# A change to a kernel

A Trainium2 kernel in raw Bass. Each change is traced through the code before it is run; then its result is given, and at the end why.

## The inputs

From the reference program:

~~~python
D_MODEL = 1024
BATCH = 1
SEQ = 256
DEPTH = 2
DEC_BATCH = 8
DEC_SEQ = 8
PAST_LEN = 256
PAGE_SIZE = 128
MIX_W = D_MODEL // 2
HG_DK = 128
HG_HEADS = MIX_W // HG_DK
HG_DV = MIX_W // HG_HEADS
HG_CHUNK = 64
NSA_HD = 64
NSA_HEADS = MIX_W // NSA_HD
NSA_KV_HEADS = 2
NSA_GROUP = NSA_HEADS // NSA_KV_HEADS
KV_W = NSA_KV_HEADS * NSA_HD
CMP_BLOCK = 32
CMP_STRIDE = 16
SLC_BLOCK = 64
TOP_N = 16
WINDOW = 512
WIN_QBLOCK = 128
SLC_QBLOCK = 64
ROPE_THETA = 500000.0
ROPE_DIM = NSA_HD // 4
D_FF = ((8 * D_MODEL // 3) + 127) // 128 * 128
CONV_W = 3
N_BRANCH = 2
NORM_EPS = 1e-6
NEG_INF = -1e30
LB_FLOOR = 1e-30
FORCE_SCORE = 1e9
IN_SIZES = (MIX_W, MIX_W, MIX_W, MIX_W, MIX_W, KV_W, KV_W, KV_W, KV_W, KV_W, KV_W, 3 * NSA_HEADS, N_BRANCH * D_MODEL)
kernel_name = 'hgrn2_nsa_convffn_hybrid_step'
~~~

The reference program's inputs, by name, type and shape:

~~~text
x_prompt: float32 [1, 256, 1024]
x_sample: float32 [8, 8, 1024]
cache_cmp_kv: float32 [2, 20, 128, 2, 2, 64]
cache_slc_kv: float32 [2, 20, 128, 2, 2, 64]
cache_win_kv: float32 [2, 8, 256, 2, 2, 64]
state_hgrn: float32 [2, 8, 4, 128, 128]
state_conv: float32 [2, 8, 2, 2816]
page_table: int32 [8, 2]
norm_mix: float32 [2, 1024]
w_in: float32 [2, 1024, 5400]
hg_lower: float32 [2, 512]
hg_norm: float32 [2, 128]
cmp_pe: float32 [2, 2, 32, 64]
cmp_w1: float32 [2, 2, 32, 64, 64]
cmp_w2: float32 [2, 2, 64, 64]
w_branch: float32 [2, 2, 512, 1024]
w_out: float32 [2, 1024, 1024]
norm_ffn: float32 [2, 1024]
w_gate_up: float32 [2, 1024, 5632]
conv_w: float32 [2, 3, 2816]
conv_b: float32 [2, 2816]
w_down: float32 [2, 2816, 1024]
norm_final: float32 [1024]
~~~

## The kernel

This version passes the check below. Parts that the changes do not touch are left out, as marked.

~~~python
from contextlib import ExitStack
import concourse.bass as bass
from concourse import mybir
F32 = mybir.dt.float32
I32 = mybir.dt.int32
ALU = mybir.AluOpType
ACT = mybir.ActivationFunctionType
AX = mybir.AxisListType
P = 128
D, DEPTH, SEQ, NSEQ, STEPS, PAST = 1024, 2, 256, 8, 8, 256
PAGE, NPAGE, POOLN = 128, 2, 20
MIX, HH, HD = 512, 4, 128
NH, KVH, GRP, ND = 8, 2, 4, 64
KD = D // P
SMP = NSEQ * STEPS
T = SEQ + SMP
DFF = 2816
NJ = DFF // P
JPB = 2
NCB = 15
NCS = NSEQ + 1
CHUNK = 64
NEG = -1e30
EPS = 1e-6
SCALE = ND ** -0.5
DIN = 5400
C_HQ, C_HF, C_HI, C_HG, C_NQ, C_KC, C_KS, C_GT, C_MG = 0, 512, 1024, 1536, 2048, 2560, 2816, 3328, 3352
TM = [P, P, SMP]
LEVELS = [0, 1, 2, 4, 8, 16, 32]
SLOT = 4096
NSLOT = 4
MGB = 6
DOWN = [[6, 6, 5, 5], [8, 8, 6]]
BLOCKS = (["par", "cmp", "w_kvc", "w_kvn", "w_nq", "w_hf", "w_hq", "w_cmp", "w_hi", "w_hg", "kv0", "kv1", "mg0", "mg1",
           "st0", "st1", "br0", "mg2", "br1", "mg3", "wo0", "wo1"] + [f"ff{n}" for n in range(NJ // JPB)]
          + [f"dn{mh}_{n}" for mh in range(2) for n in range(len(DOWN[mh]))])
NBLK = len(BLOCKS)
assert NBLK % NSLOT == 0
BNO = {b: n for n, b in enumerate(BLOCKS)}
DMAS = {b: 1 for b in BLOCKS}
DMAS.update(par=7, cmp=2 * NSEQ, w_kvc=2, w_cmp=4, kv0=4 * NPAGE + 4, kv1=4 * NPAGE + 4, st0=2, st1=2, br0=3,
            br1=3)
for _n in range(4):
    DMAS[f"mg{_n}"] = 2
for _n in range(NJ // JPB):
    DMAS[f"ff{_n}"] = 2
SLOT_TOTAL = [16 * sum(DMAS[b] for b in BLOCKS[s::NSLOT]) for s in range(NSLOT)]
LANDED = {b: 16 * sum(DMAS[c] for c in BLOCKS[n % NSLOT:n + 1:NSLOT]) for b, n in BNO.items()}
LAST_USE = {"par": "cst", "w_kvc": "kvc2", "w_kvn": "kvn2", "w_nq": "nq3", "w_hf": "hf3",
            "w_hq": "hq3", "w_cmp": "vc2", "w_hi": "hi2", "kv0": "ov5", "kv1": "ov7", "w_hg": "hg3"}
LAST_USE.update({f"mg{n}": f"mgb{2 * n + 1}" for n in range(4)})
LAST_USE.update({f"{b}{n}": f"{u}{4 * n + 3}" for b, u in (("br", "brb"), ("wo", "wo")) for n in range(2)})
LAST_USE.update({f"ff{n}": f"u{JPB * n + JPB - 1}" for n in range(NJ // JPB)})
LAST_USE.update({f"dn{mh}_{len(DOWN[mh]) - 1}": f"dn{mh}_3" for mh in range(2)})
UNITS = [(i, g) for i in range(2) for g in range(KVH)]
def mm_plan():
    out = [(f"kvc{i}", "A") for i in range(3)] + [(f"kvn{i}", "A") for i in range(3)]
    out += [(f"nq{m}", "A") for m in range(4)] + [(f"hf{h}", "A") for h in range(HH)]
    out += [(f"hq{h}", "V") for h in range(HH)] + [(f"hi{i}", "A") for i in range(3)]
    out += [(f"hg{h}", "V") for h in range(HH)]
    for m in range(KD):
        out += [(f"mga{m}", "A"), (f"mgb{m}", "A")]
    out += [(f"wo{m}", "V") for m in range(KD)]
    for j in range(NJ):
        out += [(f"g{j}", "A"), (f"u{j}", "V")]
    return out + [(f"dn0_{m}", "V") for m in range(4)]
# ... lines 67 to 94 left out
def level_plan(k):
    return [(f"lv{k}", "V")] + ([(f"lvs{k}", "V")] if LEVELS[k] < STEPS else [])
MM_PLAN, AX_PLAN = mm_plan(), ax_plan()
class Banks:
    def __init__(self, plan, banks, full, emptied):
        self.no = {name: n for n, (name, _) in enumerate(plan)}
        self.plan, self.banks, self.full, self.emptied = plan, banks, full, emptied
    def bank(self, name):
        return self.banks[self.no[name] % len(self.banks)]
    def filled(self, name):
        return self.full, self.no[name] + 1
    def emptied_at(self, name):
        n = self.no[name]
        who = self.plan[n][1]
        return self.emptied[who], sum(1 for _, e in self.plan[:n + 1] if e == who)
    def vacant(self, name):
        n = self.no[name] - len(self.banks)
        return self.emptied_at(self.plan[n][0]) if n >= 0 else None
class Steps:
    def __init__(self, eng):
        self.eng, self.count, self.last = eng, {}, None
    def up(self, sem):
        self.count[sem.name] = self.count.get(sem.name, 0) + 1
        self.last = (sem, self.count[sem.name])
        return sem, 1
    def settled(self):
        return self.last
CONST = {}
# ... lines 123 to 128 left out
NCONST = _at
def hybrid_step(nc, x_prompt, x_sample, cache_cmp, cache_slc, cache_win, state_hgrn, state_conv, page_table, norm_mix,
# ... lines 131 to 134 left out
    with ctx:
        def sb(name, cols, dt=F32):
            return ctx.enter_context(nc.sbuf_tensor(name, [P, cols], dt))
        def sem(name):
            return ctx.enter_context(nc.semaphore(name))
        ring = sb("ring", NSLOT * SLOT)
        xT = sb("xT", KD * T)[:, :].rearrange("p (k t) -> p k t", k=KD)
        hT = sb("hT", KD * T)[:, :].rearrange("p (k t) -> p k t", k=KD)
        cst_all = sb("consts", NCONST)
        mixb = sb("mixb", 14592)
        attb = sb("attb", 4608)
        kvb = sb("kvb", 2 * 4 * PAST)
        kvT = kvb[:, :].rearrange("p (w b t) -> p w b t", w=2, b=4)
        qT = sb("qT", 4 * T)[:, :].rearrange("p (m t) -> p m t", m=4)
        qS = sb("qS", NSEQ * GRP * STEPS)[:, :].rearrange("p (b r s) -> p b r s", b=NSEQ, r=GRP)
        ctok = sb("ctok", 3 * 256)[:, :].rearrange("p (i c) -> p i c", i=3)
        stok = sb("stok", 3 * 512)[:, :].rearrange("p (i c) -> p i c", i=3)
        ktn = sb("ktn", 2 * T)[:, :].rearrange("p (w t) -> p w t", w=2)
        vc = sb("vc", NCS * 2 * ND)[:, :].rearrange("p (s g d) -> p s g d", s=NCS, g=2)
        kcT = sb("kcT", NCS * NCB)[:, :].rearrange("p (s n) -> p s n", s=NCS)
        oN = sb("oN", 4 * T)[:, :].rearrange("p (m t) -> p m t", m=4)
        gts = sb("gts", 3 * 24)[:, :].rearrange("p (i c) -> p i c", i=3)
        gsel = sb("gsel", 12)[:, :].rearrange("p (h c) -> p h c", h=2)
        gtmp = sb("gtmp", 24)
        prm = sb("prm", 160)
        cstT = sb("cstT", NJ * 16)[:, :].rearrange("p (j c) -> p j c", j=NJ)
        glast = kvb[:, 512:512 + NJ * 18].rearrange("p (j c) -> p j c", j=NJ)
# ... lines 162 to 164 left out
        rs = kvb[:, 0:T]
# ... lines 166 to 174 left out
        def con(name, rows=P):
            a, b = CONST[name]
            return cst_all[0:rows, a:b]
        ident, ones = con("ident"), con("ones")
        def part(buf, at, cols):
            return buf[:, at:at + cols]
        def heads(at):
            return part(mixb, at, HH * T).rearrange("p (h t) -> p h t", h=HH)
# ... lines 183 to 191 left out
        sP = part(mixb, 11520, 4 * 512).rearrange("p (c h v) -> p c h v", c=4, h=HH)
        vX = part(mixb, 13568, NSEQ * P).rearrange("p (b v) -> p b v", b=NSEQ)
        sq = part(mixb, 0, KD * T).rearrange("p (k t) -> p k t", k=KD)
        act = part(mixb, 0, NJ * T).rearrange("p (j t) -> p j t", j=NJ)
        xin = part(mixb, 4096, 3 * D).rearrange("p (i c) -> p i c", i=3)
        yout = part(mixb, 4096, 3 * D).rearrange("p (i c) -> p i c", i=3)
        cmpT = attb[:, :].rearrange("p (v g s t) -> p v g s t", v=2, g=2, s=NCS)
# ... lines 199 to 210 left out
        GX = SEQ + 2 + NSEQ * (STEPS + 2)
        gext = [part(attb, GX * n, GX) for n in range(2)]
        cvt = [part(attb, 680 + T * n, T) for n in range(2)]
        cvo = part(attb, 1320, DFF)
        S1 = CHUNK
        def slot(b):
            s = BNO[b] % NSLOT
            return ring[:, s * SLOT:(s + 1) * SLOT]
        def kt_of(b, n, width):
            return slot(b)[:, 0:n * width].rearrange("p (k c) -> p k c", k=n)
        mmb = [ctx.enter_context(nc.psum_tensor(f"mm{n}", [P, 512], F32)) for n in range(4)]
        axb = [ctx.enter_context(nc.psum_tensor(f"ax{n}", [P, 512], F32)) for n in range(4)]
        landed = [sem(f"ring_landed{s}") for s in range(NSLOT)]
        arrived, cleared = sem("arrived"), sem("cleared")
        spare = sem("spare")
        consts_in, copied = sem("consts_in"), sem("window_copied")
        first = {}
        def lsem(name):
            s = sem(name)
            first.setdefault("range", []).append(s)
            return s
        down_read = lsem("down_block_read")
        stored = lsem("outputs_stored")
        state_stored = [lsem("state_stored0"), lsem("state_stored1")]
        mm_full, mm_act, mm_dve = lsem("mm_full"), lsem("mm_emptied_by_act"), lsem("mm_emptied_by_dve")
        ax_full, ax_act, ax_dve = lsem("ax_full"), lsem("ax_emptied_by_act"), lsem("ax_emptied_by_dve")
        dve_step, act_step, pool_step = lsem("dve_step"), lsem("act_step"), lsem("pool_step")
        squares_dve, squares_act, rs_ready, h_ready = (lsem("squares_dve"), lsem("squares_act"), lsem("rs_ready"),
                                                       lsem("h_ready"))
        x_ready = lsem("x_ready")
# ... lines 241 to 253 left out
        pre_ready, tap_ready, conv_ready, gelu_ready, act_ready = (lsem("prefix_ready"), lsem("tap_ready"),
                                                                   lsem("conv_ready"), lsem("gelu_ready"),
                                                                   lsem("act_ready"))
        glast_ready, cvo_ready, xin_in, y_ready = lsem("glast_ready"), lsem("cvo_ready"), lsem("x_in"), lsem("y_ready")
        reset = first["range"]
        nums = sorted(s.num for s in reset)
        assert nums == list(range(nums[0], nums[0] + len(nums)))
        MM = Banks(MM_PLAN, mmb, mm_full, {"A": mm_act, "V": mm_dve})
        AXR = Banks(AX_PLAN, axb, ax_full, {"A": ax_act, "V": ax_dve})
        NSTORE_LAYER = 2 + 3 + 3 + 1 + 2
        def landed_at(b, l):
            return landed[BNO[b] % NSLOT], l * SLOT_TOTAL[BNO[b] % NSLOT] + LANDED[b]
        def depart(eng, l):
            eng.sem_inc(arrived, 1)
            eng.wait_ge(cleared, l + 1)
        block = ctx.enter_context(nc.Block())
        @block.sync
        def _(sp):
            def ld(b, out, in_):
                sp.dma_start(out, in_).then_inc(landed[BNO[b] % NSLOT], 16)
            def page(n, lay):
                pg = sp.value_load(pages[0:1, n:n + 1], min_val=0, max_val=POOLN - 1)
                return lay * POOLN + pg
            def lay1(x, lay):
                return x[bass.DynSlice(lay, 1)] if not isinstance(lay, int) else x[lay:lay + 1]
            def load(b, lay):
# ... lines 280 to 338 left out
                else:
# ... lines 340 to 345 left out
                    if b == "w_kvc":
                        ld(b, v[:, :, 256:280], lay1(w, lay)[:, :, C_GT:C_GT + 24].rearrange(
                            "o (k p) c -> p (o k) c", p=P))
            def store(out, in_, s=stored):
                sp.dma_start(out, in_).then_inc(s, 16)
            def flat3(x, lay):
                return lay1(x, lay).rearrange("o b s v g d -> (o b s) (v g d)")
            def stores_before(b, lay):
# ... lines 354 to 358 left out
                                "o (a t) v g d -> (o a) (t v g d)", a=8)).then_inc(copied, 16)
                if b == "w_hi":
                    sp.wait_ge(mm_act, 3)
                    store(lay1(cmp_p, lay).rearrange("o b (p a) v g d -> (o b p) a (v g d)", a=2), ctok[:, 0:2, :])
                    store(flat3(cmp_s, lay), ctok[0:SMP, 2, :])
                    sp.wait_ge(k_roped, 3)
                    for w, (op, os) in enumerate(((slc_p, slc_s), (win_p, None))):
                        store(lay1(op, lay).rearrange("o b (i p) v g d -> (o b p) i (v g d)", p=P),
                              stok[:, 0:2, 256 * w:256 * w + 256])
                        if os is not None:
                            store(flat3(os, lay), stok[0:SMP, 2, 256 * w:256 * w + 256])
                    store(lay1(win_s, lay)[:, :, PAST - STEPS:PAST].rearrange("o b s v g d -> (o b) s (v g d)"),
                          stok[0:SMP, 2, 256:512])
                if b == BLOCKS[-1]:
                    sp.wait_ge(cvo_ready, 6)
                    store(lay1(cv_p, lay).rearrange("o b w c -> (o b w) c"), cvo[0:2, :])
                    store(lay1(cv_s, lay).rearrange("o b w c -> (o b w) c"), cvo[2:18, :])
                if b == "st0":
                    sp.wait_ge(s_ready, 4)
                    store(lay1(hg_p, lay).rearrange("o b h p v -> p (o b h) v"), sP[:, 3])
                if b in ("st0", "st1"):
                    n = int(b[2])
                    v = slot(b)[:, 0:2048].rearrange("p (h b v) -> p h b v", h=2, b=NSEQ)
                    for h in range(2):
                        sp.wait_ge(sn_ready, 2 * n + h + 1)
                        store(lay1(hg_s, lay)[:, :, 2 * n + h].rearrange("o b p v -> p (o b) v"), v[:, h],
                              state_stored[n])
# ... lines 386 to 395 left out
            def clear(l):
                sp.wait_ge(arrived, 4 * (l + 1))
                sp.sem_inc(spare, 1)
                sp.sem_clear(range(nums[0], nums[-1] + 1))
                sp.sem_inc(cleared, 1)
            def layer(lay, last):
                for n, b in enumerate(BLOCKS):
                    stores_before(b, lay)
                    if n + NSLOT < NBLK or not last:
                        if b == "cmp":
                            sp.wait_ge(rows_ready, NSEQ)
                        elif b in LAST_USE:
                            R = MM if LAST_USE[b] in MM.no else AXR
                            sp.wait_ge(*R.filled(LAST_USE[b]))
                        elif b.startswith("dn"):
                            sp.wait_ge(down_read, [c for c in BLOCKS if c[:2] == "dn" and c not in LAST_USE].index(b) + 1)
                        load(BLOCKS[(n + NSLOT) % NBLK], lay + (n + NSLOT) // NBLK)
                sp.wait_ge(stored, 16 * NSTORE)
                clear(lay + 1)
            NSTORE = 2 + 2 + 1 + 1 + 1 + 2
            clear(0)
            with sp.Fori(0, DEPTH - 1) as lay:
                layer(lay, False)
            layer(DEPTH - 1, True)
            sp.wait_ge(y_ready, 1)
            store(y_p.rearrange("b (i p) c -> p (b i) c", p=P), yout[:, 0:2, :])
            store(y_s.rearrange("b s c -> (b s) c"), yout[0:SMP, 2, :])
            sp.wait_ge(stored, 32)
            sp.wait_ge(copied, 16 * DEPTH * NSEQ)
        @block.tensor
        def _(pe):
            def begin(R, name):
                w = R.vacant(name)
                if w:
                    pe.wait_ge(*w)
                return R.bank(name)
            def mm(out, lhsT, rhs, start, stop):
                return nc.tensor.matmul(out, lhsT, rhs, start=start, stop=stop)
            def tr(out, in_):
                return nc.tensor.transpose(out, in_, ident[0:in_.shape[0], 0:in_.shape[0]])
# ... lines 436 to 448 left out
            def norm(name, l_sq):
                bank = begin(AXR, name)
                for k in range(KD):
                    if k == 0:
                        pe.wait_ge(squares_dve, l_sq)
                    if k == 4:
                        pe.wait_ge(squares_act, l_sq)
                    last = mm(bank[:, 0:T], ones, sq[:, k, :], k == 0, k == KD - 1)
                last.then_inc(ax_full, 1)
            def feature_tile(name, w, cols, need_h=None):
                bank = begin(MM, name)
                for k in range(KD):
                    if need_h is not None:
                        pe.wait_ge(h_ready, need_h + k + 1)
                    last = mm(bank[:, 0:T], cols(w, k), hT[:, k, :], k == 0, k == KD - 1)
                last.then_inc(mm_full, 1)
            def plain(w, c0):
                return lambda v, k: v[:, k, c0:c0 + P]
            def hgrn_values(i, l):
                if i == 0:
                    pe.wait_ge(*landed_at("w_hi", l))
                w = kt_of("w_hi", KD, 512)
                bank = begin(MM, f"hi{i}")
                for k in range(KD):
                    last = mm(bank[0:TM[i], :], hT[:, k, P * i:P * i + TM[i]], w[:, k, :], k == 0, k == KD - 1)
                last.then_inc(mm_full, 1)
            def out_gate(h, l):
                if h == 0:
                    pe.wait_ge(*landed_at("w_hg", l))
                w = kt_of("w_hg", KD, 512)
                feature_tile(f"hg{h}", w, plain(w, P * h))
            def merge_gates(m, l):
                mg = f"mg{m // 2}"
                if m % 2 == 0:
                    pe.wait_ge(*landed_at(mg, l))
                w = kt_of(mg, KD, 512)
                feature_tile(f"mga{m}", w, plain(w, P * (m % 2)))
                feature_tile(f"mgb{m}", w, plain(w, 256 + P * (m % 2)))
# ... lines 487 to 583 left out
            def layer(l):
# ... lines 585 to 788 left out
                for m in range(KD):
                    if m % 4 == 0:
                        pe.wait_ge(*landed_at(f"wo{m // 4}", l))
                    w = kt_of(f"wo{m // 4}", KD, 512)
                    bank = begin(MM, f"wo{m}")
                    for k in range(KD):
                        if m == 0:
                            pe.wait_ge(merged_ready, k + 1)
                        last = mm(bank[:, 0:T], w[:, k, P * (m % 4):P * (m % 4) + P], merged[:, k, :], k == 0, k == KD - 1)
                    last.then_inc(mm_full, 1)
                norm("norm2", 2)
                for j in range(NJ):
                    b = f"ff{j // JPB}"
                    if j % JPB == 0:
                        pe.wait_ge(*landed_at(b, l))
                    w = kt_of(b, KD, 512)
                    feature_tile(f"g{j}", w, plain(w, P * (j % JPB)), KD if j == 0 else None)
                    feature_tile(f"u{j}", w, plain(w, 256 + P * (j % JPB)))
                for mh, R in ((0, MM), (1, AXR)):
                    if mh == 1:
                        pe.wait_ge(glast_ready, 1)
                        for n in range(6):
                            bank = begin(AXR, f"cv{n}")
                            for y in range(4 if n < 5 else 2):
                                last = tr(bank[0:18, P * y:P * y + P], glast[:, 4 * n + y, :])
                            last.then_inc(ax_full, 1)
                    k = 0
                    for n, kn in enumerate(DOWN[mh]):
                        b = f"dn{mh}_{n}"
                        pe.wait_ge(*landed_at(b, l))
                        w = kt_of(b, kn, 512)
                        for kk in range(kn):
                            for m in range(4):
                                bank = begin(R, f"dn{mh}_{m}") if k == 0 else R.bank(f"dn{mh}_{m}")
                                if mh == 0 and m == 0:
                                    pe.wait_ge(act_ready, k + 1)
                                last = mm(bank[:, 0:T], w[:, kk, P * m:P * m + P], act[:, k, :], k == 0, k == NJ - 1)
                                if k == NJ - 1:
                                    last.then_inc(R.full, 1)
                            k += 1
                        if k < NJ:
                            last.then_inc(down_read, 1)
                pe.wait_ge(x_ready, 2 * KD)
            with pe.Fori(0, DEPTH) as l:
                layer(l)
# ... lines 834 to 853 left out
        def _(sc):
            def A(out, in_, f, **kw):
                return nc.scalar.activation(out, in_, f, **kw)
# ... lines 857 to 860 left out
            def norm(st, src_wait, n, bank):
                if src_wait:
                    sc.wait_ge(*src_wait)
                A(sq[:, 4:8, :], xT[:, 4:8, :], ACT.Square).then_inc(*st.up(squares_act))
                sc.wait_ge(*bank[1])
                A(rs[:, 0:T], bank[0][:, 0:T], ACT.Ln, bias=epsb[:, 0:1], scale=1.0 / D).then_inc(*st.up(ax_act))
                sc.wait_ge(*st.settled())
                A(rs[:, 0:T], rs[:, 0:T], ACT.Exp, scale=-0.5).then_inc(*st.up(rs_ready))
            def layer(l):
                st = Steps(sc)
                AB, MB = AXR.bank, MM.bank
                def take(R, name):
                    sc.wait_ge(*R.filled(name))
                    return R.bank(name)
# ... lines 875 to 917 left out
                def hgrn_values(i):
                    bank = take(MM, f"hi{i}")
                    A(vH[0:TM[i], i, :], bank[0:TM[i], :], ACT.Copy).then_inc(*st.up(mm_act))
                def out_gate(h):
                    bank = take(MM, f"hg{h}")
                    A(gH[:, h, :], bank[:, 0:T], ACT.Sigmoid).then_inc(*st.up(sig_ready))
                def merge_gates(m):
                    for dst, name in ((merged[:, m, :], f"mga{m}"), (mgs[:, m % MGB, :], f"mgb{m}")):
                        bank = take(MM, name)
                        if m >= MGB and name[2] == "b":
                            sc.wait_ge(merged_ready, m - MGB + 1)
                        A(dst, bank[:, 0:T], ACT.Sigmoid).then_inc(*st.up(mm_act))
# ... lines 930 to 965 left out
                for hb in range(2):
# ... lines 967 to 970 left out
                    for g in range(KVH):
# ... lines 972 to 987 left out
                        A(snewT[0:SMP, 0:2, :].rearrange("p x c -> p (x c)"), bank[0:SMP, 0:256], ACT.Copy)
                        A(snewT[0:NCB, 2, :], bank[0:NCB, 256:384], ACT.Copy).then_inc(*st.up(ax_act))
                sc.wait_ge(kl_ready, len(LEVELS) + 1)
                for h in range(HH):
                    sc.wait_ge(*AXR.emptied_at(f"oo{h}"))
                    A(sqH[:, h, :], oS[:, h, :], ACT.Square).then_inc(*st.up(sqo_ready))
                merge_gates(4)
                for h in range(HH):
                    bank = take(AXR, f"on{h}")
                    A(rsH[:, h, :], bank[:, 0:T], ACT.Ln, bias=epsb[:, 0:1], scale=1.0 / HD).then_inc(*st.up(ax_act))
                sc.wait_ge(*st.settled())
                A(rsH[:, :, :], rsH[:, :, :], ACT.Exp, scale=-0.5).then_inc(*st.up(rso_ready))
                for m in range(5, KD):
                    merge_gates(m)
                norm(st, (x_ready, KD), 2, (AB("norm2"), AXR.filled("norm2")))
                for j in range(NJ):
                    bank = take(MM, f"g{j}")
                    gx, cv = gext[j % 2], cvt[j % 2]
                    if j == 0:
                        sc.wait_ge(pre_ready, 1)
                    if j >= 2:
                        sc.wait_ge(conv_ready, j - 1)
                        sc.wait_ge(pre_ready, j + 1)
                        sc.wait_ge(act_ready, j - 1)
                    A(gx[:, 2:2 + SEQ], bank[:, 0:SEQ], ACT.Copy)
                    A(gx[:, 2 + SEQ:GX].rearrange("p (b s) -> p b s", b=NSEQ)[:, :, 2:2 + STEPS],
                      bank[:, SEQ:T].rearrange("p (b s) -> p b s", b=NSEQ), ACT.Copy)
                    A(cv, bank[:, 0:T], ACT.Identity, bias=prm[:, 17 + j:18 + j],
                      scale=prm[:, 39 + 2 * NJ + j:40 + 2 * NJ + j]).then_inc(*st.up(mm_act))
                    sc.wait_ge(conv_ready, j + 1)
                    A(cv, cv, ACT.Gelu_apprx_tanh).then_inc(*st.up(gelu_ready))
                sc.wait_ge(*st.settled())
            with sc.Fori(0, DEPTH) as l:
                layer(l)
                depart(sc, l + 1)
            norm(Steps(sc), None, 1, (axb[0], (ax_full, 1)))
        @block.vector
        def _(ve):
            V = nc.vector
# ... lines 1027 to 1035 left out
            def link(ins):
                ins.then_inc(*st.up(dve_step))
                ve.wait_ge(*st.settled())
# ... lines 1039 to 1054 left out
            def make_h(st, n, gain):
                ve.wait_ge(rs_ready, n)
                for k in range(KD):
                    V.scalar_tensor_tensor(hT[:, k, :], xT[:, k, :], gain[:, k:k + 1], rs[:, 0:T], ALU.mult,
                                           ALU.mult).then_inc(*st.up(h_ready))
            def layer(l):
                st = Steps(ve)
                def link(ins):
                    ins.then_inc(*st.up(dve_step))
                    ve.wait_ge(*st.settled())
                def take(R, name):
                    ve.wait_ge(*R.filled(name))
                    return R.bank(name)
# ... lines 1068 to 1143 left out
                def normalise(n, cols):
                    link(V.tensor_scalar(sm[:, cols], sm[:, cols], 1e-30, None, ALU.max))
                    link(V.reciprocal(sm[:, cols], sm[:, cols]))
                def out_gate(h):
                    ve.wait_ge(sig_ready, 2 * HH + h + 1)
                    V.tensor_tensor(gH[:, h, :], MM.bank(f"hg{h}")[:, 0:T], gH[:, h, :], ALU.mult).then_inc(
                        *st.up(mul_ready))
                    ve.wait_ge(*st.settled())
                    ve.sem_inc(*st.up(mm_dve))
# ... lines 1153 to 1304 left out
                for m in range(KD):
                    ve.wait_ge(mm_act, 17 + 2 * m + 2)
                    for buf, name in ((merged[:, m, :], f"bra{m}"), (mgs[:, m % MGB, :], f"brb{m}")):
                        bank = take(AXR, name)
                        V.tensor_tensor(buf, bank[:, 0:T], buf, ALU.mult).then_inc(*st.up(ax_dve))
                for m in range(KD):
                    bank = take(MM, f"wo{m}")
                    V.tensor_tensor(xT[:, m, :], xT[:, m, :], bank[:, 0:T], ALU.add).then_inc(*st.up(x_ready))
                    ve.wait_ge(*st.settled())
                    ve.sem_inc(*st.up(mm_dve))
                V.tensor_tensor(sq[:, 0:4, :], xT[:, 0:4, :], xT[:, 0:4, :], ALU.mult).then_inc(*st.up(squares_dve))
                make_h(st, 2, prm[:, 8:16])
                for j in range(NJ):
                    gx, cv = gext[j % 2], cvt[j % 2]
                    ve.wait_ge(mm_act, 33 + j + 1)
                    ve.wait_ge(pre_ready, j + 1)
                    gs3 = gx[:, 2 + SEQ:GX].rearrange("p (b s) -> p b s", b=NSEQ)
# ... lines 1322 to 1330 left out
                    last.then_inc(*st.up(conv_ready))
                    ve.wait_ge(gelu_ready, j + 1)
                    bank = take(MM, f"u{j}")
                    V.tensor_tensor(act[:, j, :], cv, bank[:, 0:T], ALU.mult).then_inc(*st.up(act_ready))
                    ve.wait_ge(*st.settled())
                    ve.sem_inc(*st.up(mm_dve))
                for m in range(4):
                    bank = take(MM, f"dn0_{m}")
                    V.tensor_tensor(xT[:, m, :], xT[:, m, :], bank[:, 0:T], ALU.add).then_inc(*st.up(x_ready))
                for n in range(6):
                    bank = take(AXR, f"cv{n}")
                    w = P * (4 if n < 5 else 2)
                    V.tensor_copy(cvo[0:18, 512 * n:512 * n + w], bank[0:18, 0:w]).then_inc(*st.up(cvo_ready))
                    ve.wait_ge(*st.settled())
                    ve.sem_inc(*st.up(ax_dve))
                for m in range(4):
                    bank = take(AXR, f"dn1_{m}")
                    V.tensor_tensor(xT[:, 4 + m, :], xT[:, 4 + m, :], bank[:, 0:T], ALU.add).then_inc(*st.up(x_ready))
                ve.wait_ge(*st.settled())
            with ve.Fori(0, DEPTH) as l:
                layer(l)
                depart(ve, l + 1)
            st = Steps(ve)
            V.tensor_tensor(sq[:, 0:4, :], xT[:, 0:4, :], xT[:, 0:4, :], ALU.mult).then_inc(*st.up(squares_dve))
            make_h(st, 1, pro[:, 8:16])
            n = 0
# ... lines 1357 to 1365 left out
        def _(po):
            G = nc.gpsimd
# ... lines 1368 to 1371 left out
                def link(ins):
                    ins.then_inc(*st.up(pool_step))
                    po.wait_ge(*st.settled())
                def pair_rows(q, src):
                    G.tensor_copy(craw[:, q, :].rearrange("p (x a d) -> p x a d", x=4, a=2),
                                  src.rearrange("p a (x d) -> p x a d", x=4)).then_inc(*st.up(rows_ready))
# ... lines 1378 to 1470 left out
def shape_constants(np):
    out = np.zeros((P, NCONST), np.float32)
    def put(name, v):
        a, b = CONST[name]
        v = np.asarray(v, np.float32)
        out[:v.shape[0], a:b] = v.reshape(v.shape[0], -1)
# ... lines 1477 to 1486 left out
    def angles(pos):
        return pos.astype(np.float32)[:, None] * inv[None, :].astype(np.float32)
    pos = np.concatenate([np.arange(SEQ), PAST + np.tile(np.arange(STEPS), NSEQ)])
    def table(pos):
        ang = angles(pos)
        c, s = np.ones((ND, len(pos)), np.float32), np.zeros((ND, len(pos)), np.float32)
        c[:half] = c[half:2 * half] = np.cos(ang).T
        s[:half] = s[half:2 * half] = np.sin(ang).T
        return np.tile(c, (2, 1)), np.tile(s, (2, 1))
# ... lines 1496 to 1525 left out
_INS = ["x_prompt", "x_sample", "cache_cmp_kv", "cache_slc_kv", "cache_win_kv", "state_hgrn", "state_conv", "page_table",
        "norm_mix", "w_in", "hg_lower", "hg_norm", "cmp_pe", "cmp_w1", "cmp_w2", "w_branch", "w_out", "norm_ffn",
        "w_gate_up", "conv_w", "conv_b", "w_down", "norm_final"]
_KV = (2, KVH, ND)
_OUTS = [(1, SEQ, D), (NSEQ, STEPS, D), (DEPTH, 1, SEQ) + _KV, (DEPTH, NSEQ, STEPS) + _KV, (DEPTH, 1, SEQ) + _KV,
         (DEPTH, NSEQ, STEPS) + _KV, (DEPTH, 1, SEQ) + _KV, (DEPTH, NSEQ, PAST) + _KV, (DEPTH, 1, HH, HD, HD),
         (DEPTH, NSEQ, HH, HD, HD), (DEPTH, 1, 2, DFF), (DEPTH, NSEQ, 2, DFF)]
def kernel(**inputs):
# ... lines 1534 to 1538 left out
    for name in _INS:
        a = np.ascontiguousarray(inputs[name])
        arrays[f"in_{name}"] = a
        args.append(nc.dram_tensor(f"in_{name}", a.shape, mybir.dt.from_np(a.dtype), kind="ExternalInput").ap())
    a = shape_constants(np)
    arrays["in_constants"] = a
    args.append(nc.dram_tensor("in_constants", a.shape, F32, kind="ExternalInput").ap())
    for i, shape in enumerate(_OUTS):
        args.append(nc.dram_tensor(f"out_{i}", shape, F32, kind="ExternalOutput").ap())
# ... lines 1548 to 1551 left out
~~~

## The check

Each version is built for the chip and then run in the instruction-level simulator with its race detector on. The run must end, and the outputs must be finite and agree with the reference within bounds. A version can fail by a data race, a semaphore race, a deadlock, NaN or inf, wrong values, a read of memory that it has not written, or a refusal by the build. The simulator fills memory that was never written with NaN and refuses most reads of bytes that still belong to an earlier tile. The race detector takes semaphore waits and drains, with what follows from them, as order. Queue order serves between TensorE's matmuls and transposes, except in the row-tile case below; on another engine it does not order a compute instruction's write after an earlier compute instruction's read, whatever the distance. It also counts as data races, when nothing orders them, two engines on one PSUM bank and 32-partition quadrant, reads included; two matmuls from different row tiles of one tiling mode into one bank and quadrant; and two Pool instructions in which different Q7 cores both read or both write the same 16 partitions, the cores being counted from each operand's start partition. A wait on an engine's compute instruction covers its earlier compute instructions. Most reads of SBUF or PSUM bytes last written under another tensor's name are refused, padding included.

## Change 1, to the kernel above

~~~diff
--- before.py
+++ after.py
@@ -2,6 +2,7 @@
 import concourse.bass as bass
 from concourse import mybir
 F32 = mybir.dt.float32
+F32R = mybir.dt.float32r
 I32 = mybir.dt.int32
 ALU = mybir.AluOpType
 ACT = mybir.ActivationFunctionType
@@ -52,6 +53,11 @@
 LAST_USE.update({f"{b}{n}": f"{u}{4 * n + 3}" for b, u in (("br", "brb"), ("wo", "wo")) for n in range(2)})
 LAST_USE.update({f"ff{n}": f"u{JPB * n + JPB - 1}" for n in range(NJ // JPB)})
 LAST_USE.update({f"dn{mh}_{len(DOWN[mh]) - 1}": f"dn{mh}_3" for mh in range(2)})
+SPLIT = [(f"ff{j // JPB}", j % JPB, KD) for j in range(NJ)]
+for _mh in range(2):
+    for _n, _kn in enumerate(DOWN[_mh]):
+        SPLIT += [(f"dn{_mh}_{_n}", 0, (_kn + 1) // 2), (f"dn{_mh}_{_n}", (_kn + 1) // 2, _kn // 2)]
+UNIT_COLS = 2048
 UNITS = [(i, g) for i in range(2) for g in range(KVH)]
 def mm_plan():
     out = [(f"kvc{i}", "A") for i in range(3)] + [(f"kvn{i}", "A") for i in range(3)]
@@ -137,22 +143,27 @@
             return ctx.enter_context(nc.sbuf_tensor(name, [P, cols], dt))
         def sem(name):
             return ctx.enter_context(nc.semaphore(name))
+        ring_at = (nc.sbuf_base + 31) // 32 * 32
         ring = sb("ring", NSLOT * SLOT)
         xT = sb("xT", KD * T)[:, :].rearrange("p (k t) -> p k t", k=KD)
+        hT_at = (nc.sbuf_base + 31) // 32 * 32
         hT = sb("hT", KD * T)[:, :].rearrange("p (k t) -> p k t", k=KD)
         cst_all = sb("consts", NCONST)
+        mixb_at = (nc.sbuf_base + 31) // 32 * 32
         mixb = sb("mixb", 14592)
         attb = sb("attb", 4608)
+        work_at = (nc.sbuf_base + 31) // 32 * 32
+        work = sb("work", 7048)
         kvb = sb("kvb", 2 * 4 * PAST)
         kvT = kvb[:, :].rearrange("p (w b t) -> p w b t", w=2, b=4)
-        qT = sb("qT", 4 * T)[:, :].rearrange("p (m t) -> p m t", m=4)
-        qS = sb("qS", NSEQ * GRP * STEPS)[:, :].rearrange("p (b r s) -> p b r s", b=NSEQ, r=GRP)
-        ctok = sb("ctok", 3 * 256)[:, :].rearrange("p (i c) -> p i c", i=3)
-        stok = sb("stok", 3 * 512)[:, :].rearrange("p (i c) -> p i c", i=3)
-        ktn = sb("ktn", 2 * T)[:, :].rearrange("p (w t) -> p w t", w=2)
-        vc = sb("vc", NCS * 2 * ND)[:, :].rearrange("p (s g d) -> p s g d", s=NCS, g=2)
-        kcT = sb("kcT", NCS * NCB)[:, :].rearrange("p (s n) -> p s n", s=NCS)
-        oN = sb("oN", 4 * T)[:, :].rearrange("p (m t) -> p m t", m=4)
+        qT = work[:, 0:4 * T].rearrange("p (m t) -> p m t", m=4)
+        qS = work[:, 1280:1536].rearrange("p (b r s) -> p b r s", b=NSEQ, r=GRP)
+        ktn = work[:, 1536:1536 + 2 * T].rearrange("p (w t) -> p w t", w=2)
+        vc = work[:, 2176:2176 + NCS * 2 * ND].rearrange("p (s g d) -> p s g d", s=NCS, g=2)
+        kcT = work[:, 3328:3328 + NCS * NCB].rearrange("p (s n) -> p s n", s=NCS)
+        ctok = work[:, 5000:5768].rearrange("p (i c) -> p i c", i=3)
+        stok = work[:, 3464:5000].rearrange("p (i c) -> p i c", i=3)
+        oN = work[:, 5768:5768 + 4 * T].rearrange("p (m t) -> p m t", m=4)
         gts = sb("gts", 3 * 24)[:, :].rearrange("p (i c) -> p i c", i=3)
         gsel = sb("gsel", 12)[:, :].rearrange("p (h c) -> p h c", h=2)
         gtmp = sb("gtmp", 24)
@@ -192,7 +203,13 @@
         sP = part(mixb, 11520, 4 * 512).rearrange("p (c h v) -> p c h v", c=4, h=HH)
         vX = part(mixb, 13568, NSEQ * P).rearrange("p (b v) -> p b v", b=NSEQ)
         sq = part(mixb, 0, KD * T).rearrange("p (k t) -> p k t", k=KD)
-        act = part(mixb, 0, NJ * T).rearrange("p (j t) -> p j t", j=NJ)
+        ring_r = nc.alloc_sbuf_tensor_at("ring_low", [P, NSLOT * SLOT], F32R, offset=ring_at)
+        work_r = nc.alloc_sbuf_tensor_at("high_parts", [P, 2 * UNIT_COLS + KD * T], F32R, offset=work_at)
+        act_r = nc.alloc_sbuf_tensor_at("act_parts", [P, 2 * NJ * T], F32R, offset=mixb_at)
+        h_low = nc.alloc_sbuf_tensor_at("h_low", [P, KD * T], F32R, offset=hT_at)[:, :].rearrange(
+            "p (k t) -> p k t", k=KD)
+        h_high = part(work_r, 2 * UNIT_COLS, KD * T).rearrange("p (k t) -> p k t", k=KD)
+        act_high, act_low = (part(act_r, NJ * T * n, NJ * T).rearrange("p (j t) -> p j t", j=NJ) for n in range(2))
         xin = part(mixb, 4096, 3 * D).rearrange("p (i c) -> p i c", i=3)
         yout = part(mixb, 4096, 3 * D).rearrange("p (i c) -> p i c", i=3)
         cmpT = attb[:, :].rearrange("p (v g s t) -> p v g s t", v=2, g=2, s=NCS)
@@ -216,6 +233,17 @@
         def slot(b):
             s = BNO[b] % NSLOT
             return ring[:, s * SLOT:(s + 1) * SLOT]
+        def unit_of(u, buf):
+            b, a, n = SPLIT[u]
+            s = (BNO[b] % NSLOT) * SLOT
+            if b[:2] == "ff":
+                return buf[:, s:s + SLOT].rearrange("p (k h c) -> p k h c", k=KD, h=4)[:, :, a::2, :]
+            return buf[:, s + 512 * a:s + 512 * (a + n)].rearrange("p (k h c) -> p k h c", k=n, h=4)
+        def unit_high(u):
+            b, _, n = SPLIT[u]
+            at = UNIT_COLS * (u % 2)
+            h = 2 if b[:2] == "ff" else 4
+            return work_r[:, at:at + n * h * P].rearrange("p (k h c) -> p k h c", k=n, h=h)
         def kt_of(b, n, width):
             return slot(b)[:, 0:n * width].rearrange("p (k c) -> p k c", k=n)
         mmb = [ctx.enter_context(nc.psum_tensor(f"mm{n}", [P, 512], F32)) for n in range(4)]
@@ -229,7 +257,9 @@
             s = sem(name)
             first.setdefault("range", []).append(s)
             return s
-        down_read = lsem("down_block_read")
+        down_read = lsem("down_unit_read")
+        kv_stored = lsem("keys_and_values_stored")
+        w_high, w_low, h_hi, h_lo = lsem("weights_high"), lsem("weights_low"), lsem("h_high"), lsem("h_low_ready")
         stored = lsem("outputs_stored")
         state_stored = [lsem("state_stored0"), lsem("state_stored1")]
         mm_full, mm_act, mm_dve = lsem("mm_full"), lsem("mm_emptied_by_act"), lsem("mm_emptied_by_dve")
@@ -260,7 +290,14 @@
         assert nums == list(range(nums[0], nums[0] + len(nums)))
         MM = Banks(MM_PLAN, mmb, mm_full, {"A": mm_act, "V": mm_dve})
         AXR = Banks(AX_PLAN, axb, ax_full, {"A": ax_act, "V": ax_dve})
-        NSTORE_LAYER = 2 + 3 + 3 + 1 + 2
+        down_units = [u for u, (b, _, _) in enumerate(SPLIT) if b[:2] == "dn"]
+        down_inner = [u for u in down_units if u + 1 < len(SPLIT) and SPLIT[u + 1][0][:3] == SPLIT[u][0][:3]]
+        def unit_read(u):
+            if u < NJ:
+                return MM.filled(f"u{u}")
+            if u in down_inner:
+                return down_read, down_inner.index(u) + 1
+            return (MM if SPLIT[u][0][2] == "0" else AXR).filled(f"{SPLIT[u][0][:3]}_3")
         def landed_at(b, l):
             return landed[BNO[b] % NSLOT], l * SLOT_TOTAL[BNO[b] % NSLOT] + LANDED[b]
         def depart(eng, l):
@@ -359,16 +396,16 @@
                                 "o (a t) v g d -> (o a) (t v g d)", a=8)).then_inc(copied, 16)
                 if b == "w_hi":
                     sp.wait_ge(mm_act, 3)
-                    store(lay1(cmp_p, lay).rearrange("o b (p a) v g d -> (o b p) a (v g d)", a=2), ctok[:, 0:2, :])
-                    store(flat3(cmp_s, lay), ctok[0:SMP, 2, :])
+                    store(lay1(cmp_p, lay).rearrange("o b (p a) v g d -> (o b p) a (v g d)", a=2), ctok[:, 0:2, :], kv_stored)
+                    store(flat3(cmp_s, lay), ctok[0:SMP, 2, :], kv_stored)
                     sp.wait_ge(k_roped, 3)
                     for w, (op, os) in enumerate(((slc_p, slc_s), (win_p, None))):
                         store(lay1(op, lay).rearrange("o b (i p) v g d -> (o b p) i (v g d)", p=P),
-                              stok[:, 0:2, 256 * w:256 * w + 256])
+                              stok[:, 0:2, 256 * w:256 * w + 256], kv_stored)
                         if os is not None:
-                            store(flat3(os, lay), stok[0:SMP, 2, 256 * w:256 * w + 256])
+                            store(flat3(os, lay), stok[0:SMP, 2, 256 * w:256 * w + 256], kv_stored)
                     store(lay1(win_s, lay)[:, :, PAST - STEPS:PAST].rearrange("o b s v g d -> (o b) s (v g d)"),
-                          stok[0:SMP, 2, 256:512])
+                          stok[0:SMP, 2, 256:512], kv_stored)
                 if b == BLOCKS[-1]:
                     sp.wait_ge(cvo_ready, 6)
                     store(lay1(cv_p, lay).rearrange("o b w c -> (o b w) c"), cvo[0:2, :])
@@ -408,11 +445,11 @@
                             R = MM if LAST_USE[b] in MM.no else AXR
                             sp.wait_ge(*R.filled(LAST_USE[b]))
                         elif b.startswith("dn"):
-                            sp.wait_ge(down_read, [c for c in BLOCKS if c[:2] == "dn" and c not in LAST_USE].index(b) + 1)
+                            sp.wait_ge(*unit_read(max(u for u in down_units if SPLIT[u][0] == b)))
                         load(BLOCKS[(n + NSLOT) % NBLK], lay + (n + NSLOT) // NBLK)
                 sp.wait_ge(stored, 16 * NSTORE)
                 clear(lay + 1)
-            NSTORE = 2 + 2 + 1 + 1 + 1 + 2
+            NSTORE = 1 + 2
             clear(0)
             with sp.Fori(0, DEPTH - 1) as lay:
                 layer(lay, False)
@@ -461,6 +498,18 @@
                     if need_h is not None:
                         pe.wait_ge(h_ready, need_h + k + 1)
                     last = mm(bank[:, 0:T], cols(w, k), hT[:, k, :], k == 0, k == KD - 1)
+                last.then_inc(mm_full, 1)
+            def split_products(out, high, low, x_high, x_low, start, stop):
+                mm(out, high, x_high, start, False)
+                mm(out, high, x_low, False, False)
+                return mm(out, low, x_high, False, stop)
+            def split_tile(name, u, h, need_h):
+                bank = begin(MM, name)
+                for k in range(KD):
+                    if need_h:
+                        pe.wait_ge(h_lo, k + 1)
+                    last = split_products(bank[:, 0:T], unit_high(u)[:, k, h, :], unit_of(u, ring_r)[:, k, h, :],
+                                          h_high[:, k, :], h_low[:, k, :], k == 0, k == KD - 1)
                 last.then_inc(mm_full, 1)
             def plain(w, c0):
                 return lambda v, k: v[:, k, c0:c0 + P]
@@ -798,36 +847,33 @@
                     last.then_inc(mm_full, 1)
                 norm("norm2", 2)
                 for j in range(NJ):
-                    b = f"ff{j // JPB}"
-                    if j % JPB == 0:
-                        pe.wait_ge(*landed_at(b, l))
-                    w = kt_of(b, KD, 512)
-                    feature_tile(f"g{j}", w, plain(w, P * (j % JPB)), KD if j == 0 else None)
-                    feature_tile(f"u{j}", w, plain(w, 256 + P * (j % JPB)))
-                for mh, R in ((0, MM), (1, AXR)):
-                    if mh == 1:
+                    pe.wait_ge(w_low, j + 1)
+                    split_tile(f"g{j}", j, 0, j == 0)
+                    split_tile(f"u{j}", j, 1, False)
+                for u in down_units:
+                    b, a, kn = SPLIT[u]
+                    mh, n = int(b[2]), int(b[4:])
+                    R = (MM, AXR)[mh]
+                    if u == NJ + 2:
                         pe.wait_ge(glast_ready, 1)
-                        for n in range(6):
-                            bank = begin(AXR, f"cv{n}")
-                            for y in range(4 if n < 5 else 2):
-                                last = tr(bank[0:18, P * y:P * y + P], glast[:, 4 * n + y, :])
+                        for c in range(6):
+                            bank = begin(AXR, f"cv{c}")
+                            for y in range(4 if c < 5 else 2):
+                                last = tr(bank[0:18, P * y:P * y + P], glast[:, 4 * c + y, :])
                             last.then_inc(ax_full, 1)
-                    k = 0
-                    for n, kn in enumerate(DOWN[mh]):
-                        b = f"dn{mh}_{n}"
-                        pe.wait_ge(*landed_at(b, l))
-                        w = kt_of(b, kn, 512)
-                        for kk in range(kn):
-                            for m in range(4):
-                                bank = begin(R, f"dn{mh}_{m}") if k == 0 else R.bank(f"dn{mh}_{m}")
-                                if mh == 0 and m == 0:
-                                    pe.wait_ge(act_ready, k + 1)
-                                last = mm(bank[:, 0:T], w[:, kk, P * m:P * m + P], act[:, k, :], k == 0, k == NJ - 1)
-                                if k == NJ - 1:
-                                    last.then_inc(R.full, 1)
-                            k += 1
-                        if k < NJ:
-                            last.then_inc(down_read, 1)
+                    pe.wait_ge(w_low, u + 1)
+                    for kk in range(kn):
+                        k = sum(DOWN[mh][:n]) + a + kk
+                        for m in range(4):
+                            bank = begin(R, f"dn{mh}_{m}") if k == 0 else R.bank(f"dn{mh}_{m}")
+                            if mh == 0 and m == 0:
+                                pe.wait_ge(act_ready, k + 1)
+                            last = split_products(bank[:, 0:T], unit_high(u)[:, kk, m, :], unit_of(u, ring_r)[:, kk, m, :],
+                                                  act_high[:, k, :], act_low[:, k, :], k == 0, k == NJ - 1)
+                            if k == NJ - 1:
+                                last.then_inc(R.full, 1)
+                    if u in down_inner:
+                        last.then_inc(down_read, 1)
                 pe.wait_ge(x_ready, 2 * KD)
             with pe.Fori(0, DEPTH) as l:
                 layer(l)
@@ -999,8 +1045,24 @@
                 A(rsH[:, :, :], rsH[:, :, :], ACT.Exp, scale=-0.5).then_inc(*st.up(rso_ready))
                 for m in range(5, KD):
                     merge_gates(m)
+                def split(u):
+                    if u == 0:
+                        sc.wait_ge(kv_stored, 16 * 6)
+                    if u == 0 or SPLIT[u][0] != SPLIT[u - 1][0]:
+                        sc.wait_ge(*landed_at(SPLIT[u][0], l))
+                        sc.sem_inc(spare, 1)
+                    if u >= 2:
+                        sc.wait_ge(*unit_read(u - 2))
+                    A(unit_high(u), unit_of(u, ring), ACT.Copy).then_inc(*st.up(w_high))
+                split(0)
+                split(1)
                 norm(st, (x_ready, KD), 2, (AB("norm2"), AXR.filled("norm2")))
+                for k in range(KD):
+                    sc.wait_ge(h_ready, KD + k + 1)
+                    A(h_high[:, k, :], hT[:, k, :], ACT.Copy).then_inc(*st.up(h_hi))
                 for j in range(NJ):
+                    if j:
+                        split(j + 1)
                     bank = take(MM, f"g{j}")
                     gx, cv = gext[j % 2], cvt[j % 2]
                     if j == 0:
@@ -1016,6 +1078,8 @@
                       scale=prm[:, 39 + 2 * NJ + j:40 + 2 * NJ + j]).then_inc(*st.up(mm_act))
                     sc.wait_ge(conv_ready, j + 1)
                     A(cv, cv, ACT.Gelu_apprx_tanh).then_inc(*st.up(gelu_ready))
+                for u in range(NJ + 1, len(SPLIT)):
+                    split(u)
                 sc.wait_ge(*st.settled())
             with sc.Fori(0, DEPTH) as l:
                 layer(l)
@@ -1307,14 +1371,30 @@
                     for buf, name in ((merged[:, m, :], f"bra{m}"), (mgs[:, m % MGB, :], f"brb{m}")):
                         bank = take(AXR, name)
                         V.tensor_tensor(buf, bank[:, 0:T], buf, ALU.mult).then_inc(*st.up(ax_dve))
+                def split(u):
+                    ve.wait_ge(w_high, u + 1)
+                    V.tensor_tensor(unit_of(u, ring_r), unit_of(u, ring), unit_high(u).bitcast(F32),
+                                    ALU.subtract).then_inc(*st.up(w_low))
                 for m in range(KD):
+                    if m >= KD - 2:
+                        split(m - KD + 2)
                     bank = take(MM, f"wo{m}")
                     V.tensor_tensor(xT[:, m, :], xT[:, m, :], bank[:, 0:T], ALU.add).then_inc(*st.up(x_ready))
                     ve.wait_ge(*st.settled())
                     ve.sem_inc(*st.up(mm_dve))
                 V.tensor_tensor(sq[:, 0:4, :], xT[:, 0:4, :], xT[:, 0:4, :], ALU.mult).then_inc(*st.up(squares_dve))
-                make_h(st, 2, prm[:, 8:16])
+                ve.wait_ge(rs_ready, 2)
+                for k in range(KD + 2):
+                    if k < KD:
+                        V.scalar_tensor_tensor(hT[:, k, :], xT[:, k, :], prm[:, 8 + k:9 + k], rs[:, 0:T], ALU.mult,
+                                               ALU.mult).then_inc(*st.up(h_ready))
+                    if k >= 2:
+                        ve.wait_ge(h_hi, k - 1)
+                        V.tensor_tensor(h_low[:, k - 2, :], hT[:, k - 2, :], h_high[:, k - 2, :].bitcast(F32),
+                                        ALU.subtract).then_inc(*st.up(h_lo))
                 for j in range(NJ):
+                    if j:
+                        split(j + 1)
                     gx, cv = gext[j % 2], cvt[j % 2]
                     ve.wait_ge(mm_act, 33 + j + 1)
                     ve.wait_ge(pre_ready, j + 1)
@@ -1331,18 +1411,24 @@
                     last.then_inc(*st.up(conv_ready))
                     ve.wait_ge(gelu_ready, j + 1)
                     bank = take(MM, f"u{j}")
-                    V.tensor_tensor(act[:, j, :], cv, bank[:, 0:T], ALU.mult).then_inc(*st.up(act_ready))
+                    V.tensor_tensor(cv, cv, bank[:, 0:T], ALU.mult).then_inc(*st.up(mm_dve))
                     ve.wait_ge(*st.settled())
-                    ve.sem_inc(*st.up(mm_dve))
-                for m in range(4):
-                    bank = take(MM, f"dn0_{m}")
-                    V.tensor_tensor(xT[:, m, :], xT[:, m, :], bank[:, 0:T], ALU.add).then_inc(*st.up(x_ready))
-                for n in range(6):
-                    bank = take(AXR, f"cv{n}")
-                    w = P * (4 if n < 5 else 2)
-                    V.tensor_copy(cvo[0:18, 512 * n:512 * n + w], bank[0:18, 0:w]).then_inc(*st.up(cvo_ready))
-                    ve.wait_ge(*st.settled())
-                    ve.sem_inc(*st.up(ax_dve))
+                    link(V.tensor_copy(act_high[:, j, :], cv))
+                    V.tensor_tensor(act_low[:, j, :], cv, act_high[:, j, :].bitcast(F32), ALU.subtract).then_inc(
+                        *st.up(act_ready))
+                for u in range(NJ + 1, len(SPLIT)):
+                    if u == NJ + 3:
+                        for n in range(6):
+                            bank = take(AXR, f"cv{n}")
+                            w = P * (4 if n < 5 else 2)
+                            V.tensor_copy(cvo[0:18, 512 * n:512 * n + w], bank[0:18, 0:w]).then_inc(*st.up(cvo_ready))
+                            ve.wait_ge(*st.settled())
+                            ve.sem_inc(*st.up(ax_dve))
+                    split(u)
+                    if u == NJ + 10:
+                        for m in range(4):
+                            bank = take(MM, f"dn0_{m}")
+                            V.tensor_tensor(xT[:, m, :], xT[:, m, :], bank[:, 0:T], ALU.add).then_inc(*st.up(x_ready))
                 for m in range(4):
                     bank = take(AXR, f"dn1_{m}")
                     V.tensor_tensor(xT[:, 4 + m, :], xT[:, 4 + m, :], bank[:, 0:T], ALU.add).then_inc(*st.up(x_ready))
~~~

### Trace

1. The hunks in order:
   - F32R, SPLIT (22 ff units, 14 dn units) and UNIT_COLS are added.
   - qT, qS, ktn, vc, kcT, stok, ctok and oN move into `work` (7048 columns).
   - F32R aliases appear: ring_r, work_r, act_r, h_low.
   - unit_of, unit_high and unit_read are added.
   - Semaphores kv_stored, w_high, w_low, h_hi and h_lo are added.
   - Six stores move to kv_stored, and NSTORE becomes 3.
   - PE uses three products per tile.
   - ACT copies high parts, DVE subtracts low parts, and the cv transposes move into the dn loop.

2. Extents of the new names. In `work`: qT 0..1280, qS to 1536, ktn to 2176, vc to 3328, kcT to 3463, stok 3464..5000, ctok to 5768, oN to 7048. work_r needs 4096 + 2560 = 6656 columns, which fits. act_r needs 2·22·320 = 14080 of mixb's 14592. The eight former tensors sum to 7047, so growth is one column. Extents close.

3. Unit indexing. An ff block is k × 512 with h = g(j0), g(j1), u(j0), u(j1); `[:, :, a::2, :]` gives g and u of j = 2n + a. Unit 21 is ff10, a = 1. For dn0 with kn = 6, 6, 5, 5, the halves are 3, 3, 3, 3, 3, 2, 3, 2; k = sum + a + kk runs 0..21. dn1 gives 4, 4, 4, 4, 3, 3. The largest unit is 4·4·128 = 2048 columns. All agree.

4. Do ACT and DVE split every unit in the order PE expects? ACT does 0, 1, then j + 1 for j = 1..21 (2..22), then 23..35. DVE does 0 and 1 at m = 6, 7 of the wo loop, then the same ranges. PE waits `w_low, u + 1`, whose final value is 36. Counts match.

5. In-place low parts: DVE waits `w_high, u + 1`, then writes ring_r from ring, element over the same element. PE reads ring_r, last written under that name. ACT reads ring, last written by DMA as ring. A reload waits for u{2n+1}, for down_read or for dn{mh}_3, all after PE's reads, which follow both other engines. down_inner has 7 + 5 = 12 entries, incremented in order. Closed.

6. unit_high slot reuse: split(u) waits unit_read(u − 2). At u = 2 this is u0 filled; at u = 24, down_read ≥ 1; at u = 31, dn0_3 filled. Each is PE's last read of the slot. DVE's earlier read precedes PE's through w_low. Closed.

7. Can split(0) overwrite live qT, or stok still being stored? ACT waits `kv_stored, 96`: 2 cmp, 2 slc, win_p and win_s make six stores. It also waits for ff0, which takes br1's slot and is loaded after brb7 is filled, so PE's reads of attention operands and oN have ended. Closed for the printed readers; other readers and one-time fills are in omitted lines.

8. h: DVE writes hT[k] (h_ready), ACT copies after KD + k + 1, and DVE subtracts after `h_hi, k - 1` (k = 2 gives 1, k = 9 gives 8). The same-engine read of hT follows through ACT. PE waits `h_lo, k + 1`, which covers h_high too. Closed.

9. Does the cv move deadlock? PE at u = 24 has finished 22 and 23, then fills cv0..cv3, and cv4 needs a DVE emptying. DVE does split(23) and split(24), then drains cv before split(25). ACT's split(24) needs unit 22 read and dn0_1 landed. PE then waits w_low 25, already reached. DVE's dn0 additions come after split(32), beyond the units 22..29 that dn0 needs. No cycle.

10. cv buffers: the product is now written back into cv with mm_dve attached, a settled wait follows, and the high copy is linked before the subtract raises act_ready. ACT rewrites cv at j + 2 after `act_ready` reaches j + 1. Closed.

11. What did act_low newly cover in mixb? Previously act ended at column 7040. act_low[j] now starts at 7040 + 320·j. sP is at 11520, so sP[:, 3] is 13056..13568. act_low[18] is 12800..13120, act_low[19] is 13120..13440 and act_low[20] is 13440..13760: all three meet it.

12. Who still reads sP[:, 3]? `store(lay1(hg_p, lay)..., sP[:, 3])` at st0, a DMA incrementing `stored`. Among the printed lines, `stored` is waited only by SP at the end of the layer, `sp.wait_ge(stored, 16 * NSTORE)`. NSTORE = 1 + 2 still counts this store. The six key and value stores got a wait of their own; this one did not.

13. Could another wait cover it? DVE at j = 18 has w_high, gelu, mm_act, pre_ready and bank waits, with ACT's landed wait behind w_high. A landed wait covers ff loads that SP issued later, and state_stored counts other DMAs. The Trainium skill's DMA page says completion is not FIFO per issuing engine and that ordering comes from the DMA's own completion semaphore, so a later DMA proves nothing about this one. The printed chain from the hg_p store to act_low is empty. A few lines of stores_before are omitted; an unchanged wait on `stored` there is not shown, and none can be assumed.

14. Within a layer, the other users of mixb beyond 7040, such as vX and the head buffers, are engine operands consumed before wo; their full readers are partly omitted. Values: the high part plus the residual with three products drops only low × low, so wrong values are not expected.

15. Ranking: the slot, semaphore and dn schedules close. The open access is DVE's act_low[18..20] writing over sP[:, 3] while the hg_p store has no observed completion. It is unordered on every schedule, even though the DMA would usually have finished long before. A data race is forecast; the residual doubt is the omitted part of stores_before.

Verdict before the run: it fails with a data race (chance of passing: 27 in 100).

### Result

The version passed the check.

## Why change 1 passed

A near version deadlocked:

~~~text
DeadlockException: Deadlock detected!
simulate(): machine quiescent with 21 timeline(s) still parked — deadlock:
  core 0 I-4246: parked on SemWait { wait: SyncWait { sync_type: semaphore, id: 123, ant_name: Some("ax_emptied_by_dve"), wait_mode: sem_ge_imm, wait_value: Some(106), wait_reg: None }, receive_overhead_ns: 29 }
  core 0 I-5400: parked on SemWait { wait: SyncWait { sync_type: semaphore, id: 109, ant_name: Some("down_unit_read"), wait_mode: sem_ge_imm, wait_value: Some(3), wait_reg: None }, receive_overhead_ns: 8 }
[cut]
~~~

From that version to this one:

~~~diff
--- before.py
+++ after.py
@@ -1418,5 +1418,5 @@
                         *st.up(act_ready))
                 for u in range(NJ + 1, len(SPLIT)):
-                    if u == NJ + 5:
+                    if u == NJ + 3:
                         for n in range(6):
                             bank = take(AXR, f"cv{n}")
~~~

The place where it most easily breaks is the moved cv transposes. At `if u == NJ + 2` (u = 24) PE has read units 22 and 23 (`down_read` 2) and issues the cv tiles before reading unit 24. There are four `axb` banks, so a later cv tile, likely cv4, needs DVE to empty an earlier one. DVE drains at `if u == NJ + 3`, before split(25). To get there it needs only split(24), hence ACT's split(24), which waits `unit_read(22)`, `down_read` 1. That is already met, so PE is released.

The near version drains at NJ + 5 = 27, so DVE must first do split(26), which waits `w_high` 27. ACT's split(26) waits `unit_read(24)`, `down_read` 3. PE signals that only after unit 24, which comes after the cv tiles. The message shows both ends: `ax_emptied_by_dve` 106 and `down_unit_read` 3. DVE's wait likely lies in the cut part.

The rule comes from the code: DVE must empty the cv banks before it needs a unit whose slot is freed only after those transposes.

The suspected store of `sP[:, 3]` is also ordered, likely through the ff `landed` waits.

On a chip. No chip run of this version is shown, and a pass in the simulator leaves that open.

The trace in hindsight. Step 13 went wrong: "so a later DMA proves nothing about this one". The hazard is a write after the store's read of SBUF. The Trainium skill's DMA page says that, on one queue of one engine, a later descriptor's completion guarantees that the earlier one has finished reading, though not writing; its example of completion that is not FIFO is a later DMA on fewer engines than the earlier one. SP issues the hg_p store at st0 (block 14) and ff0's load at br1 (block 18). The store spans 128 partitions and the ff loads, whose lines are left out, likely do too, so likely all 16 engines serve each. ACT waits `landed_at(SPLIT[u][0], l)`, and DVE follows it through `w_high` before act_low[18].

Step 13's empty chain and step 15 are therefore wrong too: the chain is not empty, and "unordered on every schedule" does not follow. Step 12 leaves out only the `sp.wait_ge(stored, 32)` after the last layer, which changes nothing here; what it says of the store itself is true. Step 9 was right and closed the risk that the near version's deadlock shows.

To carry over. When bank drains and weight preparation are interleaved on one engine, check that the drain comes before the first preparation step whose slot is freed only by work queued behind the undrained banks. For an overwrite of a DMA's source, check whether a waited later DMA on the same queue and the same engines already proves the read finished.
